# A change to a kernel

A Trainium2 kernel in raw Bass. Each change is traced through the code before it is run; then its result is given, and at the end why.

## The inputs

From the reference program:

~~~python
D_MODEL = 2048
BATCH = 1
SEQ = 256
DEPTH = 1
GRID_W = 64
MIX_WIDTH = D_MODEL
NA_WIDTH = D_MODEL // 4
NA_HEAD_DIM = 64
NA_HEADS = NA_WIDTH // NA_HEAD_DIM
NA_WIN_ROWS = 8
NA_WIN_COLS = 16
RW_WIDTH = 3 * D_MODEL // 8
RW_HEAD_DIM = 64
RW_HEADS = RW_WIDTH // RW_HEAD_DIM
DECAY_LORA = 64
ICLR_LORA = 64
GATE_LORA = 128
RET_WIDTH = MIX_WIDTH - NA_WIDTH - RW_WIDTH
RET_HEAD_DIM = 128
RET_HEADS = RET_WIDTH // RET_HEAD_DIM
RET_CHUNK = 128
NA_IN_COLS = 3 * NA_WIDTH
RW_IN_COLS = 3 * RW_WIDTH + 2 * DECAY_LORA + 2 * ICLR_LORA + GATE_LORA
RET_IN_COLS = 4 * RET_WIDTH
IN_COLS = NA_IN_COLS + RW_IN_COLS + RET_IN_COLS
D_FF = 4 * D_MODEL
NORM_EPS = 1e-6
LNX_EPS = 64e-5
kernel_name = 'hybrid_natten_rwkv7_retention_encoder'
_drawn_inputs = setup_inputs
def setup_inputs(seed: int = 0) -> dict:
    key = jax.random.key(seed)
    ks = jax.random.split(key, 24)
    f32 = jnp.float32
    def nrm(k, shape, scale):
        return jax.random.normal(k, shape, f32) * scale
    def gain(k, shape, base=1.0):
        return base + 0.05 * jax.random.normal(k, shape, f32)
    return {
        'x': nrm(ks[0], (BATCH, SEQ, D_MODEL), 1.0),
        'pre_mix_g': gain(ks[1], (DEPTH, D_MODEL)),
        'w_in': nrm(ks[2], (DEPTH, D_MODEL, IN_COLS), D_MODEL ** -0.5),
        'na_rpb': nrm(ks[3], (DEPTH, NA_HEADS, 2 * NA_WIN_ROWS - 1, 2 * NA_WIN_COLS - 1), 0.5),
        'rw_mu_prev': jax.random.uniform(ks[4], (DEPTH, RW_IN_COLS), f32, 0.0, 0.5),
        'rw_mu_next': jax.random.uniform(ks[5], (DEPTH, RW_IN_COLS), f32, 0.0, 0.5),
        'rw_w0': jax.random.uniform(ks[6], (DEPTH, 2, RW_WIDTH), f32, -4.0, 1.0),
        'rw_w2': nrm(ks[7], (DEPTH, 2, DECAY_LORA, RW_WIDTH), 0.5 * DECAY_LORA ** -0.5),
        'rw_a0': nrm(ks[8], (DEPTH, 2, RW_WIDTH), 0.5),
        'rw_a2': nrm(ks[9], (DEPTH, 2, ICLR_LORA, RW_WIDTH), 0.5 * ICLR_LORA ** -0.5),
        'rw_k_k': gain(ks[10], (DEPTH, RW_WIDTH), 0.85),
        'rw_k_a': gain(ks[11], (DEPTH, RW_WIDTH), 1.0),
        'rw_r_k': nrm(ks[12], (DEPTH, RW_HEADS, RW_HEAD_DIM), 0.1),
        'rw_g2': nrm(ks[13], (DEPTH, GATE_LORA, RW_WIDTH), GATE_LORA ** -0.5),
        'rw_lnx_g': gain(ks[14], (DEPTH, RW_WIDTH)),
        'rw_lnx_b': nrm(ks[15], (DEPTH, RW_WIDTH), 0.02),
        'w_out': nrm(ks[16], (DEPTH, MIX_WIDTH, D_MODEL), MIX_WIDTH ** -0.5),
        'post_mix_g': gain(ks[17], (DEPTH, D_MODEL)),
        'pre_mlp_g': gain(ks[18], (DEPTH, D_MODEL)),
        'w_up': nrm(ks[19], (DEPTH, D_MODEL, D_FF), D_MODEL ** -0.5),
        'w_down': nrm(ks[20], (DEPTH, D_FF, D_MODEL), D_FF ** -0.5),
        'post_mlp_g': gain(ks[21], (DEPTH, D_MODEL)),
    }
def setup_inputs(seed=0):
    import zlib
    import numpy as np
    out = dict(_drawn_inputs(seed))
    spreads = {}
    factors = {'rw_w2': 2.84, 'rw_k_k': 4.04, 'rw_lnx_b': 5.356}
    for name, (base, spread) in spreads.items():
        noise = np.random.default_rng([zlib.crc32(name.encode()), seed]).standard_normal(out[name].shape)
        drawn = base * np.exp(spread * noise) if base else spread * noise
        out[name] = __import__('jax').numpy.asarray(drawn.astype(out[name].dtype))
    for name, factor in factors.items():
        out[name] = (out[name] * factor).astype(out[name].dtype)
    return out
~~~

## The kernel

This version passes the check below. Parts that the changes do not touch are left out, as marked.

~~~python
from contextlib import ExitStack
import math
import numpy as np
import concourse.bass as bass
from concourse import mybir
ALU = mybir.AluOpType
ACT = mybir.ActivationFunctionType
F32 = mybir.dt.float32
F32R = mybir.dt.float32r
AX_X = mybir.AxisListType.X
P = 128
T = 256
# ... lines 13 to 25 left out
C = 64
NC = T // C
LEVELS = [2, 4, 8, 16, 32]
EPS, LNX_EPS = 1e-6, 64e-5
DECAY = math.exp(-0.5)
# ... lines 31 to 59 left out
KEY_GAPS = 4
TURN_GAPS, TAIL_GAPS = KEY_GAPS + 2 * len(LEVELS), 3 * NC
# ... lines 62 to 89 left out
    table, at = {}, 0
# ... lines 91 to 94 left out
CST, CST_N = offsets(("ident", P), ("ones", P), ("bm", 4 * P), ("off", (len(LEVELS) + 1) * C), ("eye", C), ("keep", T))
LATE, LATE_N = offsets(("flip", P), ("win", GRID_W), ("cos", T), ("sin", T))
def constants():
# ... lines 98 to 119 left out
    off = np.stack([(j // (2 * m) == t // (2 * m)) & (j // m != t // m) for m in [1] + LEVELS], 1)
# ... lines 121 to 138 left out
def layer(nc, x, pre_mix_g, w_in, na_rpb, rw_mu_prev, rw_mu_next, rw_w0, rw_w2, rw_a0, rw_a2, rw_k_k, rw_k_a,
          rw_r_k, rw_g2, rw_lnx_g, rw_lnx_b, w_out, post_mix_g, pre_mlp_g, w_up, w_down, post_mlp_g,
          cst_d, late_d, decay_d, out):
    with ExitStack() as ctx:
# ... lines 143 to 163 left out
        bank = [psum[:, b] for b in range(8)]
# ... lines 165 to 201 left out
        cs = cut(X2, T)
        ce = cut(X2 + 256, T)
        e_inc = cut(X2 + 512, T)
# ... lines 205 to 215 left out
        gs = cut(GS, 2, C)
        state = cut(GS + 128, 2, C)
# ... lines 218 to 223 left out
        ar, bms, az, bkt, uv, ec = [], [], [], [], [], []
        for q, at in enumerate((Q0, Q1)):
            ar.append(cut(at, 2, NC, 3 * C))
            bms.append(cut(at + 1536, 4 * NC, P))
# ... lines 228 to 230 left out
            ec.append(small[:, 16 + 8 * q:24 + 8 * q].rearrange("p (d c) -> p d c", d=2))
# ... lines 232 to 273 left out
        q_s = cut(W_ + 4352, T)
        sts = cut(BK, TT, T)
        junk = cut(BK + 512, TT, P)
        v_tok = cut(BK + 768, TT, P)
        y_f = cut(1536, RET_CT, T)
        silu_s = cut(0, RET_CT, T)
        o_all = cut(LATE_W, RET_CT, TT, P)
        y_na = cut(X2 + 1536, NA_T // 3, T)
        u = cut(0, FF_T, T)
        x1 = cut(16384, TT, D)
        gains = cut(20480, D)
        relu_t = cut(22528, 2, 512)
        o_sb = cut(0, TT, D)
        y_sb = cut(0, TT, D)
        square_out = cut(8192, 2, TT, 2, HALF)
        token_scale = cut(23552, T)
        eps = small[:, 240:241]
        s = {n: sem(n) for n in (
            "x_in", "x_in_next", "ident_in", "consts_in", "vec_in", "lora_in", "g2_in", "bias_in", "table_in", "decay_in", "gain_in", "x_again", "out_written",
            "eps_set", "ss_done", "sq_done", "rs_done", "xn_ready", "xt_done", "h_hi", "h_lo",
            "vec_t", "vec_ready", "coef_ready",
            "hi_half", "lo_half", "gemm_half", "bank_free", "pad_free", "zs_ready",
# ... lines 296 to 302 stand in the diff
            "pt_done", "pt_ready", "o_done", "p_scaled", "y_na_ready",
            "silu_sig", "silu_ready", "gate_drained", "rot_in", "qk_ready", "vt_done", "v_tok_ready", "st_done", "st_ready",
            "ro_done", "ro_ready", "ret_ms", "ret_root", "ret_rs", "on_ready", "ont_done", "yf_ready", "y_hi", "y_lo", "yss_done", "ypart_done", "yroot_done", "yrs_done", "x1_ready", "hss_done", "hpart_done", "hroot_done", "hrs_done", "scale_done", "scale_ready", "up_scaled", "half_copied", "held_free",
            "relu_free", "uhi_done", "ulo_done", "o_ready",
            "dve_step")}
        raw_in = [sem(f"raw_in{r}") for r in range(RAW)]
        block = ctx.enter_context(nc.Block())
        def link(eng, counter, name, ins):
            counter[0] += 1
            ins.then_inc(s[name], 1)
            eng.wait_ge(s[name], counter[0])
        def run(pieces):
            for piece in pieces:
                piece()
        def nothing():
            pass
        def stage_a(gap, feed, tilde, products, level, chunk, starts, closing=(), tail=()):
            def turn(t):
                p = t % 2
                steps = [step for n in range(NC) for step in chunk(t - 1, 1 - p, n)] if t else [nothing] * 3 * NC
                early, between, behind = [()] * KEY_GAPS, [()] * 5, [()] * 5
                if t < RW_CT - 1:
# ... lines 325 to 327 left out
                    between = [(tl[1],), (), (), (), (tl[4],)]
# ... lines 329 to 335 left out
                products(t, p, steps[:KEY_GAPS], early)
                for n in range(len(LEVELS)):
                    level(t, p, n, steps[KEY_GAPS + 2 * n:KEY_GAPS + 2 * n + 2], between[n], behind[n])
# ... lines 339 to 342 left out
            for n in range(DENSE_GAPS):
                gap()
                if n in starts:
                    run(named[starts[n]])
            for t in range(RW_CT):
                turn(t)
            for n in range(NC):
                g, u, state = chunk(RW_CT - 1, 1, n)
# ... lines 351 to 353 left out
                run(closing[2 + 2 * n:4 + 2 * n])
                gap()
                state()
                run(tail[n:n + 1])
# ... lines 358 to 379 left out
        def backwards(tile, at):
            tokens = tile[:, at:at + GRID_W]
            steps = [list(pair) for pair in tokens.ap]
            last, count = steps[-1]
            return bass.AP(tensor=tokens.tensor, offset=tokens.offset + last * (count - 1),
                           ap=steps[:-1] + [[-last, count]])
# ... lines 386 to 414 left out
        def new_columns(matrix, d, n):
            axes = " ".join("pn"[:len(matrix.shape) - 1])
            split = matrix.rearrange(f"{axes} (b s t) -> {axes} b s t", s=2, t=LEVELS[n])
            return split[:, :, d] if len(matrix.shape) == 2 else split[:, :, :, d]
        def packed(view, n):
            axes = " ".join("pn"[:len(view.shape) - 1])
            return view.rearrange(f"{axes} (b t) -> {axes} b t", t=LEVELS[n])
        def raw_landed(eng, h):
            eng.wait_ge(raw_in[h % RAW], 16 * (h // RAW + 1))
        def chunks(view):
            return view.rearrange("p (c t) -> p c t", t=C)
# ... lines 426 to 485 left out
        def _(pool):
# ... lines 487 to 491 left out
            def feed(t):
                return [nothing] * 4
            def tilde(t, p):
# ... lines 495 to 504 left out
                def bonus():
                    pool.wait_ge(s["kd_ready"], 2 * t + 2)
                    pool.wait_ge(s["vb_done"], t)
                    pool.tensor_tensor(tmp, kd[:, 0], kd[:, 1], ALU.add).then_inc(s["kd_summed"], 1)
                    pool.tensor_copy(vst, zv[:, t]).then_inc(s["v_copied"], 1)
                def queries(d):
# ... lines 511 to 514 left out
                    a_ = ar[p][:, d]
                    pool.tensor_tensor(a_[:, :, 0:C], chunks(kkn), chunks(e_exc), ALU.mult)
                    pool.tensor_tensor(a_[:, :, C:2 * C], chunks(zr[:, t]), chunks(e_inc), ALU.mult).then_inc(
# ... lines 518 to 521 left out
                return [first, nothing, bonus_and_queries, lambda: key_rate(1), nothing, lambda: queries(1), nothing]
            def products(t, p, steps, early):
# ... lines 524 to 527 left out
                def first_inverse(d):
                    pool.wait_ge(s["bm_ready"], 4 * t + (2 * d + 2))
                    half = slice(d * NC, (d + 1) * NC)
                    if d == 0:
                        pool.wait_ge(s["query_ready"], 2 * t + 2)
                        for e in range(2):
                            h = slice(e * C, e * C + C)
                            last = pool.tensor_tensor(p1s[h, half], bms[p][h, e * NC:(e + 1) * NC, h],
# ... lines 536 to 540 left out
                    pool.tensor_tensor(zt[:, half], p1s[:, half], eye.unsqueeze(1).broadcast_to([P, NC, C]),
                                       ALU.add).then_inc(s["zt_first"], 1)
# ... lines 543 to 548 left out
                steps[0]()
                run(early[0])
# ... lines 551 to 553 left out
                for n in range(1, KEY_GAPS):
                    steps[n]()
                    run(early[n])
            def level(t, p, n, steps, between, behind):
                run(steps)
                run(between)
                run(behind)
            def chunk(b, q, n):
                def decay_state():
                    pool.wait_ge(s["s_ready"], 3 * b + n)
                    for d in range(2):
                        c = n if d == 0 else NC - 1 - n
                        last = pool.tensor_scalar(state_dec[:, d], state[:, d], ec[q][:, d, c:c + 1], None, ALU.mult)
                    last.then_inc(s["dec_ready"], 1)
                return decay_state if n in (1, 2) else nothing, nothing, nothing
            stage_a(nothing, feed, tilde, products, level, chunk, STARTS)
# ... lines 570 to 572 left out
            for h in range(NA_HEADS):
                b_h = bias[:, h].rearrange("p t (r c) -> p (t r) c", c=GRID_W)
                pool.tensor_tensor(b_h, b_h, win, ALU.add).then_inc(s["bias_ready"], 1)
            pool.wait_ge(s["y_added"], 2 * RW_CT)
# ... lines 577 to 596 left out
        def _(dve):
# ... lines 598 to 614 left out
            nxt(dve.tensor_scalar(small[:, 64:64 + RW_T], vect("mup"), -1.0, 1.0, ALU.mult, ALU.add))
            dve.tensor_tensor(small[:, 64:64 + RW_T], small[:, 64:64 + RW_T], vect("mun"), ALU.subtract).then_inc(
                s["coef_ready"], 1)
            dve.tensor_scalar(small[:, 32:32 + RW_CT], vect("ka"), -1.0, 1.0, ALU.mult, ALU.add)
# ... lines 619 to 632 left out
            def shift(g):
                tiles = group_tiles(g)
                dve.wait_ge(s["bank_free"], g + 1)
                for mu, at in (("mup", 0), ("mun", 2)):
                    for j, n in enumerate(tiles):
                        ct = RW_ORDER[n]
                        z = z_of(ct)
                        last = dve.scalar_tensor_tensor(z, zpad[:, g % 2, j, at:at + T], vect(mu)[:, ct:ct + 1], z,
                                                        ALU.mult, ALU.add)
# ... lines 642 to 667 left out
            def feed(t):
# ... lines 669 to 672 left out
                    nxt(dve.tensor_scalar(kk_ss, kk_ss, 1e-12, None, ALU.max))
                    nxt(dve.reciprocal(kk_ss, kk_ss))
                    dve.scalar_tensor_tensor(kkn, zk[:, t], small[:, 48 + t:49 + t], kk_ss, ALU.mult,
                                             ALU.mult).then_inc(s["kk_ready"], 1)
                return [nothing] * 3 + [kk_norm]
            def tilde(t, p):
                r_i = zr[:, t]
                def sums(d):
                    s_i = sig_w[:, d]
                    if t == 0 and d == 0:
                        dve.wait_ge(s["consts_in"], 16)
                    dve.wait_ge(s["lora_free"], 4 * t + (3 - 2 * d))
                    dve.wait_ge(s["exp_ready"], 6 * t + 3 * d)
                    dve.tensor_tensor_scan(cs, keep, s_i, 0.0, ALU.mult, ALU.add).then_inc(s["cum_ready"], 1)
                    dve.wait_ge(s["cum_ready"], 5 * t + (2 * d + 1))
                    if d == 0:
                        dve.tensor_tensor(ce, cs, s_i, ALU.subtract).then_inc(s["cum_ready"], 1)
                    else:
                        dve.tensor_tensor(chunks(ce), chunks(cs)[:, :, C - 1:C].broadcast_to([P, NC, C]), chunks(cs),
                                          ALU.subtract).then_inc(s["cum_ready"], 1)
                        dve.wait_ge(s["cum_ready"], 5 * t + 4)
# ... lines 694 to 701 stand in the diff
                    dve.scalar_tensor_tensor(k_[:, :, 0:C], chunks(bn), -1.0, chunks(e_inv), ALU.mult, ALU.mult)
                    dve.tensor_tensor(k_[:, :, C:2 * C], chunks(kd[:, d]), chunks(e_inv), ALU.mult).then_inc(
                        s["tilde_ready"], 1)
                return [nothing, lambda: sums(0), nothing, lambda: keys(0), lambda: sums(1), nothing, lambda: keys(1)]
            def products(t, p, steps, early):
                r_i, v_i = zr[:, t], zv[:, t]
                def bonus():
                    dve.wait_ge(s["kd_summed"], t + 1)
                    dve.scalar_tensor_tensor(tmp, tmp, vect("rk")[:, t:t + 1], r_i, ALU.mult, ALU.mult).then_inc(
                        s["bonus_in"], 1)
                def mask_products(d):
                    dve.wait_ge(s["bm_done"], 2 * t + (d + 1))
                    for e in range(2):
                        dve.tensor_tensor(bms[p][:, (2 * d + e) * NC:(2 * d + e + 1) * NC],
                                          bank[4 + e].rearrange("p (c t) -> p c t", t=P),
                                          bm_mask[:, d, e].unsqueeze(1).broadcast_to([P, NC, P]),
                                          ALU.mult).then_inc(s["bm_ready"], 1)
                def first_inverse(d):
                    half = slice(d * NC, (d + 1) * NC)
                    if d:
                        dve.wait_ge(s["bm_ready"], 4 * t + 4)
                        for e in range(2):
                            h, o = slice(e * C, e * C + C), slice((1 - e) * C, (2 - e) * C)
                            last = dve.tensor_tensor(p1s[o, half], bms[p][h, (2 + e) * NC:(3 + e) * NC, h],
# ... lines 726 to 738 left out
                steps[0]()
                gap()
                run(early[0])
# ... lines 742 to 744 left out
                steps[1]()
                first_transposed(0)
                gap()
                run(early[1])
                take_bonus()
                first_transposed(1)
                steps[2]()
                gap()
                run(early[2])
                steps[3]()
                gap()
                run(early[3])
            def level(t, p, n, steps, between, behind):
                def take_p(d):
                    half, new = slice(d * NC, (d + 1) * NC), slice(d * C // 2, (d + 1) * C // 2)
                    dve.wait_ge(s["p1_done"], 10 * t + (2 * n + d + 1))
                    p_ps = bank[4 + d][:, 0:T // 2].rearrange("p (n t) -> p n t", t=C // 2)
                    if n < len(LEVELS) - 1:
                        wide = [P, NC, C // 2 // LEVELS[n], LEVELS[n]]
                        dve.tensor_tensor(packed(p1s[:, half, new], n), packed(p_ps, n),
                                          new_columns(off[:, n + 1], d, n).unsqueeze(1).broadcast_to(wide),
                                          ALU.mult).then_inc(s["p1_ready"], 1)
                        return
                    dve.scalar_tensor_tensor(p1s[:, half, new], p_ps, off[:, n + 1, d * C // 2:d * C // 2 + 1],
                                             eye[:, new].unsqueeze(1).broadcast_to([P, NC, C // 2]), ALU.mult,
                                             ALU.add).then_inc(s["p1_ready"], 1)
                def take_q(d):
                    if n == len(LEVELS) - 1:
                        return
                    half = slice(d * NC, (d + 1) * NC)
                    dve.wait_ge(s["q_done"], 10 * t + (2 * n + d + 1))
# ... lines 776 to 781 stand in the diff
                    else:
                        transposed(zt, zd, d, "zt_ready")
                take_p(0)
                take_p(1)
                run(steps[:1])
                gap()
                run(between)
# ... lines 789 to 802 stand in the diff
                        s["u_high"], 1)
                def new_state():
                    if n == NC - 1:
                        return
                    dve.wait_ge(s["s_done"], 3 * b + (n + 1))
                    if n:
                        dve.wait_ge(s["dec_ready"], 2 * b + n)
                    for d in range(2):
                        c = n if d == 0 else NC - 1 - n
                        new = bank[3][:, d * C:(d + 1) * C]
                        if n == 0:
                            last = dve.tensor_scalar(state[:, d], new, ec[q][:, d, c:c + 1], None, ALU.mult)
                        else:
                            last = dve.scalar_tensor_tensor(state[:, d], new, ec[q][:, d, c:c + 1], state_dec[:, d],
                                                            ALU.mult, ALU.add)
                    last.then_inc(s["s_ready"], 1)
                def add_y():
                    if n < 2:
                        return
                    dve.wait_ge(s["y_done"], 4 * b + (n + 1))
# ... lines 823 to 834 stand in the diff
                mean, rstd = small[:, 96:96 + N][:, cols], small[:, 128:128 + N][:, cols]
                sq = ysq[:, cols]
                wide = [P, (tiles.stop - tiles.start) * NC, C]
                def sums():
                    dve.wait_ge(s["y_added"], 2 * tiles.stop)
                    nxt(dve.tensor_reduce(mean, y, AX_X, ALU.add))
                def centre():
                    nxt(dve.tensor_scalar(mean, mean, -1.0 / C, None, ALU.mult))
                    nxt(dve.tensor_tensor(y, y, mean.unsqueeze(2).broadcast_to(wide), ALU.add))
                def squares():
                    dve.wait_ge(s["bkt_done"], RW_CT)
                    nxt(dve.tensor_tensor(sq, y, y, ALU.mult))
                def variance():
                    nxt(dve.tensor_reduce(rstd, sq, AX_X, ALU.add))
                def mean_square():
                    dve.tensor_scalar(rstd, rstd, 1.0 / C, LNX_EPS, ALU.mult, ALU.add).then_inc(s["ln_ms"], 1)
                def scale():
                    dve.wait_ge(s["ln_root"], count)
                    nxt(dve.reciprocal(rstd, rstd))
                    dve.tensor_tensor(y, y, rstd.unsqueeze(2).broadcast_to(wide), ALU.mult).then_inc(s["ln_ready"], 1)
                return [sums, centre, squares, variance, mean_square, scale]
            N = RW_CT * NC
            stage_a(gap, feed, tilde, products, level, chunk, STARTS, closing=norm_steps(slice(0, RW_CT - 1), 1))
            gap()
            def take_turned(t):
                dve.wait_ge(s["yt_done"], t // 2 + 1)
                dve.tensor_scalar(y_rw[:, t], yt_bank[t // 2][:, (t % 2) * T:(t % 2 + 1) * T], vect("lg")[:, t:t + 1],
                                  vect("lb")[:, t:t + 1], ALU.mult, ALU.add).then_inc(s["yt_taken"], 1)
# ... lines 863 to 869 left out
            dve.wait_ge(s["y_added"], 2 * RW_CT)
            scale_q(0)
            run(norm_steps(slice(RW_CT - 1, RW_CT), 2))
# ... lines 873 to 878 left out
            def maxima(i):
# ... lines 880 to 882 left out
                dve.tensor_tensor(sx.rearrange("p e t k -> p e (t k)"), psum[:, 2:4],
                                  bias[:, 2 * i:2 * i + 2].rearrange("p e t k -> p e (t k)"), ALU.add).then_inc(
# ... lines 885 to 891 left out
            def summed_recurrence():
                dve.wait_ge(s["yt_taken"], RW_CT)
                dve.tensor_tensor(y_rw, y_rw, zr, ALU.add).then_inc(s["y_rw_sum"], 1)
# ... lines 895 to 898 left out
            def rotate(i):
# ... lines 900 to 908 left out
                dve.tensor_tensor(qk, qk, qk_cos, ALU.add).then_inc(s["qk_ready"], 1)
# ... lines 910 to 928 left out
            def mean_of_heads(first, end):
                ss = small[:, 176 + TT * first:176 + TT * end]
                dve.wait_ge(s["ro_ready"], 3 * end)
                dve.tensor_scalar(ss, ss, 1.0 / P, EPS, ALU.mult, ALU.add).then_inc(s["ret_ms"], 1)
# ... lines 933 to 1002 left out
            def gained(stage, t, between=nothing):
# ... lines 1004 to 1007 left out
                between()
# ... lines 1009 to 1014 left out
            def add_half(dst, t, j, rs, name):
                cols = slice(j * HALF, (j + 1) * HALF)
                dve.scalar_tensor_tensor(dst[:, t, cols], y_sb[:, t, cols], rs, x1[:, t, cols], ALU.mult,
                                         ALU.add).then_inc(s[name], 1)
# ... lines 1019 to 1042 left out
            def sum_halves(q):
# ... lines 1044 to 1046 left out
                dve.tensor_tensor(r, halves[:, :, 1], r, ALU.add).then_inc(s["bank_free"], 1)
# ... lines 1048 to 1069 left out
        def _(act):
# ... lines 1071 to 1078 left out
            for t in range(TT):
# ... lines 1080 to 1082 left out
                act.activation(small[:, 4 + t:5 + t], small[:, t:t + 1], ACT.Sqrt, bias=eps, scale=1.0 / D).then_inc(
                    s["sq_done"], 1)
            act.wait_ge(s["vec_ready"], 1)
            def split_h(gain, blocks=range(KT)):
                for k in blocks:
                    act.wait_ge(s["xt_done"], gain[1] + k + 1)
                    act.activation(act_hi[:, k], bank[2 + k % 6][:, 0:T], ACT.Copy,
                                   scale=vect(gain[0])[:, k:k + 1]).then_inc(s["h_hi"], 1)
            def hi(h):
                raw_landed(act, h)
                slot_free(act, h)
                act.activation(by_half(h, high(h)), by_pair(h, raw[:, h % RAW]), ACT.Copy).then_inc(s["hi_half"], 1)
# ... lines 1095 to 1098 left out
            def to_zs(g):
# ... lines 1100 to 1103 left out
                act.activation(zpad[:, g % 2, 0:len(tiles), 1:T + 1], ps.rearrange("p (a t) -> p a t", t=T), ACT.Copy)
                for j, n in enumerate(tiles):
                    ct = RW_ORDER[n]
                    last = act.activation(z_of(ct), ps[:, j * T:(j + 1) * T], ACT.Copy, scale=small[:, 64 + ct:65 + ct])
                last.then_inc(s["bank_free"], 1)
            def to_nr(g):
# ... lines 1110 to 1123 left out
                act.activation(cut(nr_at(j), 2 * T), bank[6 + g % 2], ACT.Copy).then_inc(s["bank_free"], 1)
# ... lines 1125 to 1141 left out
            def feed(t):
                def square():
                    act.wait_ge(s["pad_free"], 3 + GROUP_OF[K_(t)])
                    act.wait_ge(s["kk_summed"], t)
                    act.activation(kk_sq, zk[:, t], ACT.Square, scale=vect("kk")[:, t:t + 1]).then_inc(s["kk_sqd"], 1)
# ... lines 1147 to 1153 left out
                def lora():
                    act.wait_ge(s["cum_ready"], 5 * t)
                    act.wait_ge(s["kb_ready"], 2 * t)
                    act.wait_ge(s["lora_done"], t + 1)
                    for d in (1, 0):
                        for n, (dst, bias_name) in enumerate(((sig_w, "w0"), (rate, "a0"))):
                            act.activation(dst[:, d], bank[LORA_BANK[d]][:, n * T:(n + 1) * T], ACT.Sigmoid,
                                           bias=vect(bias_name)[:, d * RW_CT + t:d * RW_CT + t + 1]).then_inc(
                                s["lora_free"], 1)
                    if t == RW_CT - 1:
                        act.wait_ge(s["pad_free"], 2 + RW_GROUPS)
                        act.activation(z_gd, z_gd, ACT.Sigmoid)
                return [square, root, lora, nothing]
            def tilde(t, p):
                def key_scales():
                    act.wait_ge(s["kd_summed"], t)
                    act.wait_ge(s["tilde_ready"], 2 * t)
                    act.wait_ge(s["lora_free"], 4 * t + 4)
                    for e in range(2):
                        act.activation(kd[:, e], rate[:, e], ACT.Identity, bias=small[:, 32 + t:33 + t],
                                       scale=vect("ka")[:, t:t + 1]).then_inc(s["kd_scaled"], 1)
                def decays(d):
                    act.wait_ge(s["cum_ready"], 5 * t + (3 * d + 2))
                    act.wait_ge(s["query_ready"], 2 * t + d)
                    if d == 1:
# ... lines 1179 to 1184 stand in the diff
                    act.wait_ge(s["query_ready"], 2 * t + (d + 1))
                    for v in (ar[p][:, d], bk[:, d]):
                        last = act.activation(v[C:P, :, 2 * C:3 * C], v[C:P, :, 0:C], ACT.Copy)
                    last.then_inc(s["again_ready"], 1)
                return [key_scales, lambda: decays(0), nothing, lambda: again(0), lambda: decays(1), nothing,
                        lambda: again(1)]
            def products(t, p, steps, early):
                steps[0]()
                gap()
                run(early[0])
                steps[1]()
                gap()
                run(early[1])
                act.wait_ge(s["vb_done"], t + 1)
                uv_d = uv[p].rearrange("p (d c) e v -> p d c e v", d=2)
                v_ps = bank[2][:, 0:T].rearrange("p (c v) -> p c v", v=C)
                for d in range(2):
                    act.activation(uv_d[C:P, d, :, 0, :], v_ps[C:P], ACT.Copy)
                    last = act.activation(uv_d[0:C, d, :, 1, :], v_ps[0:C], ACT.Copy)
                last.then_inc(s["v_taken"], 1)
                act.wait_ge(s["bkt_done"], t + 1)
                for e in range(2):
                    act.activation(bkt[p][:, e], bank[4 + e].rearrange("p (n k) -> p n k", k=C), ACT.Copy).then_inc(
                        s["bkt_ready"], 1)
                steps[2]()
                gap()
                run(early[2])
                steps[3]()
                gap()
                run(early[3])
            def level(t, p, n, steps, between, behind):
                def take_inverse(d):
                    act.wait_ge(s["q_done"], 10 * t + (2 * n + d + 1))
                    act.activation(az[p][:, d * NC:(d + 1) * NC],
                                   bank[4 + d][:, T:2 * T].rearrange("p (n t) -> p n t", t=C),
# ... lines 1220 to 1238 stand in the diff
                                   ACT.Copy).then_inc(s["u_low"], 1)
                def y():
                    if n >= 2:
                        return
# ... lines 1243 to 1250 stand in the diff
                act.wait_ge(s["ln_ms"], count)
                part = rstd[:, tiles.start * NC:tiles.stop * NC]
                act.activation(part, part, ACT.Sqrt).then_inc(s["ln_root"], 1)
            def take_gate(n):
                act.wait_ge(s["gate_done"], n + 1)
                act.activation(gate[:, 2 * n:2 * n + 2].rearrange("p a t -> p (a t)"), gate_bank[n], ACT.Copy).then_inc(
                    s["gate_ready"], 1)
            stage_a(gap, feed, tilde, products, level, chunk, STARTS,
                    closing=[nothing] * 5 + [lambda: root(slice(0, RW_CT - 1), 1)],
                    tail=[lambda n=n: take_gate(n) for n in range(3)])
            for t in range(TT):
                act.wait_ge(s["vna_done"], t + 1)
                act.wait_ge(s["y_added"], 2 * RW_CT)
                act.activation(v_na[:, t], bank[t], ACT.Copy).then_inc(s["vna_ready"], 1)
            gap()
            root(slice(RW_CT - 1, RW_CT), 2)
            gap()
            def gate_heads(first, end):
                part = first // 4
                ss = small[:, 176 + TT * first:176 + TT * end]
                drained(act, NA_T + 3 * RET_CT + end - 1)
# ... lines 1272 to 1276 left out
            def head_of(n):
# ... lines 1278 to 1289 left out
                act.activation(act_hi[:, k], src, ACT.Copy).then_inc(s["y_hi"], 1)
            def weights(i):
                act.wait_ge(s["mx_ready"], i + 1)
                for e in range(2):
                    for t in range(TT):
                        n = 2 * e + t
                        act.activation(sx[:, e, t], sx[:, e, t], ACT.Exp, bias=small[:, 160 + n:161 + n],
                                       accum_out=small[:, 164 + n:165 + n]).then_inc(s["p_ready"], 1)
            def turn(i):
# ... lines 1299 to 1301 left out
                act.activation(v_tok, bank[5][:, 0:T].rearrange("p (t v) -> p t v", t=TT), ACT.Copy).then_inc(
# ... lines 1303 to 1306 left out
                if attend:
# ... lines 1308 to 1312 left out
                    for h in range(T // GRID_W):
                        last = act.activation(y_na[:, i, h * GRID_W:(h + 1) * GRID_W], backwards(bank[1], h * GRID_W),
                                              ACT.Copy)
# ... lines 1316 to 1324 left out
                act.activation(o_all[:, i].rearrange("p t v -> p (t v)"), bank[5][:, T:2 * T],
                               ACT.Copy).then_inc(s["ro_ready"], 1)
# ... lines 1327 to 1343 left out
            def half_squares(j, src, out, base, rs, count, sums_done, part_done, root_done):
# ... lines 1345 to 1347 left out
                if j == 0:
                    act.activation(rs, total, ACT.Identity, bias=eps, scale=1.0 / D).then_inc(s[part_done], 1)
                else:
                    act.wait_ge(s[part_done], count + 1)
                    act.activation(rs, total, ACT.Sqrt, bias=rs, scale=1.0 / D).then_inc(s[root_done], 1)
# ... lines 1353 to 1373 left out
            for k in range(KT):
# ... lines 1375 to 1377 left out
                act.activation(act_hi[:, k], norm_place(k), ACT.Copy, scale=vect("g2")[:, k:k + 1]).then_inc(s["h_hi"], 1)
# ... lines 1379 to 1384 left out
            act.activation(token_scale, bank[7][:, 0:T], ACT.Copy).then_inc(s["scale_ready"], 1)
            def copy_halves(q):
# ... lines 1387 to 1389 left out
                act.activation(relu_t[:, q % 2].rearrange("p (n t) -> p n t", n=2), halves[:, :, 0], ACT.Copy).then_inc(
# ... lines 1391 to 1395 left out
            def u_split(m):
                act.wait_ge(s["relu_free"], 3 + m // 2)
                act.wait_ge(s["gemm_half"], DOWN_H - 1 if m < U_RING else DOWN_H + 2 * (m - U_RING) + 2)
                act.activation(u_hi[:, m % U_RING], u[:, m], ACT.Copy).then_inc(s["uhi_done"], 1)
# ... lines 1400 to 1411 left out
        def _(pe):
# ... lines 1413 to 1462 left out
            def feed(t):
# ... lines 1464 to 1482 left out
                return [nothing, kk_sum, lora, nothing]
            def tilde(t, p):
                return [nothing] * 7
            def products(t, p, steps, early):
                def key_products(d):
                    pe.wait_ge(s["tilde_ready"], 2 * t + (d + 1))
                    pe.wait_ge(s["query_ready"], 2 * t + (d + 1))
                    pe.wait_ge(s["again_ready"], 2 * t + (d + 1))
                    for c in range(NC):
                        for e in range(2):
                            h = slice(e * C, e * C + C)
                            last = pe.matmul(bank[4 + e][:, c * P:(c + 1) * P], bk[h, d, c, e * C:e * C + P],
                                             ar[p][h, d, c, e * C:e * C + P], start=True, stop=True)
# ... lines 1496 to 1508 left out
                pe.wait_ge(s["z_ready"], 2 * t)
                key_products(0)
                steps[0]()
                gap()
                run(early[0])
                pe.wait_ge(s["bm_ready"], 4 * t + 2)
                key_products(1)
                steps[1]()
                gap()
                run(early[1])
# ... lines 1519 to 1527 left out
                steps[2]()
                gap()
                run(early[2])
                steps[3]()
                gap()
                run(early[3])
# ... lines 1534 to 1536 left out
            def level(t, p, n, steps, between, behind):
                final = n == len(LEVELS) - 1
# ... lines 1539 to 1544 left out
                def make_p():
                    pe.wait_ge(s["zd_ready"], 10 * t + (2 * n + 2))
                    for m, d, e, h, to in tiles():
                        dst = packed(bank[4 + d][to, m * C // 2:(m + 1) * C // 2], n)
                        src = new_columns(zd[h, d * NC + m], d, n)
                        last = pe.matmul(dst, bms[p][h, (2 * d + e) * NC + m, h], src, start=True, stop=True)
                        if m == NC - 1 and e == 1:
                            last.then_inc(s["p1_done"], 1)
                def make_q():
                    if n == 0:
                        pe.wait_ge(s["zt_first"], 2 * t + 2)
                    else:
                        pe.wait_ge(s["zt_ready"], 8 * t + 2 * n)
                    pe.wait_ge(s["p1_ready"], 10 * t + (2 * n + 2))
                    if final:
                        pe.wait_ge(s["unit_set"], 2 * t + 2)
                    for m, d, e, h, at in tiles():
                        if not final:
                            last = pe.matmul(bank[4 + d][h, T + m * C // 2:T + (m + 1) * C // 2], zt[at, d * NC + m],
                                             p1s[at, d * NC + m, d * C // 2:(d + 1) * C // 2], start=True, stop=True)
                        else:
                            last = pe.matmul(bank[4 + d][h, T + m * C:T + (m + 1) * C], p1s[at, d * NC + m],
                                             zt[at, d * NC + m], start=True, stop=True)
                        if m == NC - 1 and e == 1:
                            last.then_inc(s["q_done"], 1)
                make_p()
                run(steps[:1])
                gap()
                run(between)
                make_q()
                run(steps[1:])
# ... lines 1576 to 1582 stand in the diff
                    slot = (0, 1) if m < 2 else (1, 0)
                    for d in range(2):
# ... lines 1585 to 1591 stand in the diff
                def g():
                    if n in (0, 3):
                        pe.wait_ge(s["y_added"], 2 * b + n // 3)
                    else:
                        pe.wait_ge(s["y_copied"], 2 * b + n)
                    if n == 0:
                        pe.wait_ge(s["z_ready"], 2 * b + 2)
                    if n == 0:
                        pe.wait_ge(s["v_taken"], b + 1)
                        last = v_part(0)
                    if n:
                        pe.wait_ge(s["s_ready"], 3 * b + n)
                        pe.wait_ge(s["v_part"], 3 * b + n)
# ... lines 1605 to 1616 stand in the diff
                            last = pe.matmul(bank[3][h, d * C:(d + 1) * C], az[q][h, d * NC + cd[d]], gs[h, at[d]],
                                             start=True, stop=True)
                    last.then_inc(s["u_done"], 1)
                    if n:
# ... lines 1621 to 1627 stand in the diff
                def state_and_y():
                    pe.wait_ge(s["u_low"], 4 * b + (n + 1))
                    pe.wait_ge(s["u_high"], 4 * b + (n + 1))
                    if n < NC - 1:
                        for d in range(2):
                            for e in range(2):
                                last = pe.matmul(bank[3][e * C:(e + 1) * C, d * C:(d + 1) * C],
                                                 bkt[q][:, e, d * NC + cd[d]], uv[q][:, d * NC + cd[d], e],
                                                 start=True, stop=True)
                        last.then_inc(s["s_done"], 1)
# ... lines 1638 to 1644 stand in the diff
                return g, u, state_and_y
            def gate_products(n):
                pe.wait_ge(s["g2_in"], 16)
                for t in range(2 * n, 2 * n + 2):
                    last = pe.matmul(gate_bank[n][:, (t % 2) * T:(t % 2 + 1) * T], g2s[:, t * P:(t + 1) * P], z_gd,
                                     start=True, stop=True)
                last.then_inc(s["gate_done"], 1)
            def turn_y(tiles):
                for t in tiles:
                    for c in range(NC):
                        for e in range(2):
                            h, o = slice(e * C, e * C + C), slice((1 - e) * C, (2 - e) * C)
                            at = (t % 2) * T + c * C
                            last = pe.matmul(yt_bank[t // 2][h, at:at + C], zk[o, t, c * C:(c + 1) * C], ident[o, o],
                                             start=True, stop=True)
                    if t % 2:
                        last.then_inc(s["yt_done"], 1)
            def turn_first():
                pe.wait_ge(s["gate_ready"], 2)
                pe.wait_ge(s["ln_ready"], 1)
                turn_y(range(0, RW_CT - 2))
# ... lines 1666 to 1668 left out
            pe.wait_ge(s["y_added"], 2 * RW_CT)
# ... lines 1670 to 1854 left out
~~~

## The check

Each version is built for the chip and then run in the instruction-level simulator with its race detector on. The run must end, and the outputs must be finite and agree with the reference within bounds. A version can fail by a data race, a semaphore race, a deadlock, NaN or inf, wrong values, a read of memory that it has not written, or a refusal by the build. The simulator fills memory that was never written with NaN and refuses most reads of bytes that still belong to an earlier tile.

## Change 1, to the kernel above

~~~diff
--- before.py
+++ after.py
@@ -296,7 +296,7 @@
             "lora_done", "lora_free", "wd_ready", "quarter_done", "kk_sqd", "kk_summed", "kk_root", "kk_ready",
             "cum_ready", "exp_ready", "kb_ready", "bonus_in", "kd_scaled", "kd_ready", "kd_summed", "v_copied", "tilde_ready", "again_ready", "bm_done",
             "bkt_done", "vb_done", "bm_ready", "bkt_ready", "v_taken", "bonus_out", "query_ready", "zd_ready", "zt_ready", "zt_first", "unit_set", "p0_low", "p0_high",
-            "p1_done", "v_part", "p1_ready", "q_done", "z_ready", "gy_done", "g_low", "g_high", "u_done", "u_low", "u_high",
+            "p1_done", "v_part", "p1_ready", "q_done", "z_ready", "gy_done", "g_ready", "u_done", "u_low", "u_high",
             "s_done", "s_ready", "dec_ready", "y_done", "y_copied", "y_added",
             "ln_ms", "ln_root", "ln_ready", "gate_done", "gate_ready", "yt_done", "yt_taken", "y_rw_sum", "y_rw_ready",
             "bias_ready", "vna_done", "vna_ready", "q_ready", "sc_done", "biased", "mx_ready", "p_ready", "rinv_ready",
@@ -694,8 +694,6 @@
                         dve.tensor_tensor(cs, ce, s_i, ALU.add).then_inc(s["cum_ready"], 1)
                 def keys(d):
                     dve.wait_ge(s["exp_ready"], 6 * t + (3 * d + 3))
-                    last_t = C - 1 if d == 0 else 0
-                    dve.tensor_copy(ec[p][:, d], chunks(e_inc)[:, :, last_t])
                     dve.wait_ge(s["kd_ready"], 2 * t + (d + 1))
                     dve.wait_ge(s["kb_ready"], 2 * t + (d + 1))
                     k_ = bk[:, d]
@@ -776,6 +774,9 @@
                     q_ps = bank[4 + d][:, T:T + T // 2].rearrange("p (n t) -> p n t", t=C // 2)
                     z_new = new_columns(zd[:, half], d, n)
                     dve.tensor_tensor(z_new, packed(q_ps, n), z_new, ALU.add).then_inc(s["zd_ready"], 1)
+                def turn_q(d):
+                    if n == len(LEVELS) - 1:
+                        return
                     dve.wait_ge(s["zd_ready"], 10 * t + (2 * (n + 1) + d + 1))
                     if d:
                         crossed(zt, zd, "zt_ready")
@@ -789,14 +790,13 @@
                 take_q(0)
                 take_q(1)
                 run(steps[1:])
+                turn_q(0)
+                turn_q(1)
                 gap()
                 run(behind)
             def chunk(b, q, n):
-                gy = [bank[e][:, 0:2 * C].rearrange("p (d v) -> p d v", d=2) for e in range(2)]
+                g_ps, y_ps = (bank[e][:, 0:2 * C].rearrange("p (d v) -> p d v", d=2) for e in range(2))
                 both = slice(n, 2 * NC - n, 2 * NC - 1 - 2 * n)
-                def g():
-                    dve.wait_ge(s["gy_done"], 4 * b + (n + 1))
-                    dve.tensor_copy(gs[C:P], gy[1][C:P]).then_inc(s["g_high"], 1)
                 def u():
                     dve.wait_ge(s["u_done"], 4 * b + (n + 1))
                     dve.tensor_copy(uv[q][C:P, both, 1], bank[3][C:P, 0:2 * C].rearrange("p (d v) -> p d v", d=2)).then_inc(
@@ -823,12 +823,11 @@
                     dve.wait_ge(s["y_copied"], 2 * b + 2)
                     y_i = chunks(zk[:, b])
                     order = slice(NC - 1 - n, n + 1, 2 * n - NC + 1)
-                    dve.tensor_tensor(y_i[0:C, order], gy[1][0:C], y_i[0:C, order], ALU.add)
-                    dve.tensor_tensor(y_i[C:P, order], gy[0][C:P], y_i[C:P, order], ALU.add).then_inc(s["y_added"], 1)
+                    dve.tensor_tensor(y_i[:, order], y_ps, y_i[:, order], ALU.add).then_inc(s["y_added"], 1)
                 def state_and_y():
                     new_state()
                     add_y()
-                return g, u, state_and_y
+                return nothing, u, state_and_y
             def norm_steps(tiles, count):
                 cols = slice(tiles.start * NC, tiles.stop * NC)
                 y = zk.rearrange("p i (c v) -> p (i c) v", v=C)[:, cols]
@@ -1179,6 +1178,11 @@
                         act.wait_ge(s["tilde_ready"], 2 * t + 1)
                     act.activation(e_inc, cs, ACT.Exp, scale=-DECAY).then_inc(s["exp_ready"], 1)
                     act.activation(e_exc, ce, ACT.Exp, scale=-DECAY).then_inc(s["exp_ready"], 1)
+                    last_t = C - 1 if d == 0 else 0
+                    if t >= 2:
+                        act.wait_ge(s["dec_ready"], 2 * (t - 1))
+                        act.wait_ge(s["s_ready"], 3 * (t - 1))
+                    act.activation(ec[p][:, d], chunks(cs)[:, :, last_t], ACT.Exp, scale=-DECAY)
                     act.activation(e_inv, cs, ACT.Exp, scale=DECAY).then_inc(s["exp_ready"], 1)
                 def again(d):
                     act.wait_ge(s["tilde_ready"], 2 * t + (d + 1))
@@ -1220,19 +1224,22 @@
                                    ACT.Copy).then_inc(s["z_ready"], 1)
                 run(steps[:1])
                 gap()
-                run(between)
                 if n == len(LEVELS) - 1:
                     take_inverse(0)
                     take_inverse(1)
-                run(steps[1:])
+                    run(steps[1:])
+                    run(between)
+                else:
+                    run(between)
+                    run(steps[1:])
                 gap()
                 run(behind)
             def chunk(b, q, n):
-                gy = [bank[e][:, 0:2 * C].rearrange("p (d v) -> p d v", d=2) for e in range(2)]
+                g_ps, y_ps = (bank[e][:, 0:2 * C].rearrange("p (d v) -> p d v", d=2) for e in range(2))
                 both = slice(n, 2 * NC - n, 2 * NC - 1 - 2 * n)
                 def g():
                     act.wait_ge(s["gy_done"], 4 * b + (n + 1))
-                    act.activation(gs[0:C], gy[0][0:C], ACT.Copy).then_inc(s["g_low"], 1)
+                    act.activation(gs, g_ps, ACT.Copy).then_inc(s["g_ready"], 1)
                 def u():
                     act.wait_ge(s["u_done"], 4 * b + (n + 1))
                     act.activation(uv[q][0:C, both, 0], bank[3][0:C, 0:2 * C].rearrange("p (d v) -> p d v", d=2),
@@ -1243,8 +1250,7 @@
                     act.wait_ge(s["y_done"], 4 * b + (n + 1))
                     y_i = chunks(zk[:, b])
                     order = slice(n, NC - n, NC - 1 - 2 * n)
-                    act.activation(y_i[0:C, order], gy[1][0:C], ACT.Copy)
-                    act.activation(y_i[C:P, order], gy[0][C:P], ACT.Copy).then_inc(s["y_copied"], 1)
+                    act.activation(y_i[:, order], y_ps, ACT.Copy).then_inc(s["y_copied"], 1)
                 return g, u, y
             rstd = small[:, 128:128 + RW_CT * NC]
             def root(tiles, count):
@@ -1576,7 +1582,7 @@
                 gap()
                 run(behind)
             def chunk(b, q, n):
-                gy = [bank[e][:, 0:2 * C].rearrange("p (d v) -> p d v", d=2) for e in range(2)]
+                g_ps, y_ps = (bank[e][:, 0:2 * C].rearrange("p (d v) -> p d v", d=2) for e in range(2))
                 cd = (n, NC - 1 - n)
                 at = (0, 1) if n < 2 else (1, 0)
                 def v_part(m):
@@ -1585,7 +1591,7 @@
                         c = (m, NC - 1 - m)[d]
                         for e in range(2):
                             h, o = slice(e * C, e * C + C), slice((1 - e) * C, (2 - e) * C)
-                            last = pe.matmul(gy[e][h, slot[d]], bms[q][o, (2 * d + e) * NC + c, h],
+                            last = pe.matmul(g_ps[h, slot[d]], bms[q][o, (2 * d + e) * NC + c, h],
                                              uv[q][o, d * NC + c, e], start=d == 0, stop=m == 0,
                                              skip_group_check=True)
                     return last
@@ -1605,12 +1611,11 @@
                         for d in range(2):
                             for e in range(2):
                                 h = slice(e * C, e * C + C)
-                                last = pe.matmul(gy[e][h, at[d]], ar[q][h, d, cd[d], 2 * e * C:2 * e * C + C], state[h, d],
+                                last = pe.matmul(g_ps[h, at[d]], ar[q][h, d, cd[d], 2 * e * C:2 * e * C + C], state[h, d],
                                                  start=False, stop=True, skip_group_check=True)
                     last.then_inc(s["gy_done"], 1)
                 def u():
-                    pe.wait_ge(s["g_low"], 4 * b + (n + 1))
-                    pe.wait_ge(s["g_high"], 4 * b + (n + 1))
+                    pe.wait_ge(s["g_ready"], 4 * b + (n + 1))
                     for d in range(2):
                         for e in range(2):
                             h = slice(e * C, e * C + C)
@@ -1621,7 +1626,7 @@
                         for d in range(2):
                             for e in range(2):
                                 h, o = slice(e * C, e * C + C), slice((1 - e) * C, (2 - e) * C)
-                                pe.matmul(gy[e][o, at[d]], ar[q][h, d, cd[d], C:2 * C], state[h, d], start=d == 0,
+                                pe.matmul(y_ps[o, at[d]], ar[q][h, d, cd[d], C:2 * C], state[h, d], start=d == 0,
                                           stop=False, skip_group_check=True)
                     if n < NC - 1:
                         v_part(n + 1).then_inc(s["v_part"], 1)
@@ -1638,7 +1643,7 @@
                     for d in range(2):
                         for e in range(2):
                             o = slice((1 - e) * C, (2 - e) * C)
-                            last = pe.matmul(gy[e][o, at[d]], bms[q][:, (2 * d + e) * NC + cd[d], o],
+                            last = pe.matmul(y_ps[o, at[d]], bms[q][:, (2 * d + e) * NC + cd[d], o],
                                              uv[q][:, d * NC + cd[d], e], start=n == 0 and d == 0, stop=True,
                                              skip_group_check=True)
                     last.then_inc(s["y_done"], 1)
~~~

### Trace

1. The hunks, in diff order:
   - Names: `g_low`, `g_high` become `g_ready`.
   - DVE `keys`: the copy of `e_inc` columns into `ec[p][:, d]` is removed.
   - DVE `level`: the turning part of `take_q` becomes `turn_q`, run after `steps[1:]`; touches `zd`, `zt`, `zd_ready`, `zt_ready`.
   - DVE `chunk`: `gy` becomes `g_ps` (bank 0) and `y_ps` (bank 1). `g` is dropped, and `add_y` is one instruction.
   - ACT `decays`: waits on `dec_ready` and `s_ready` for t >= 2, then an Exp from `cs` into `ec[p][:, d]`.
   - ACT `level`: order of `between` and `steps[1:]` at the final level.
   - ACT `chunk`: `g` copies all of `gs`; `y` is one copy.
   - PE `chunk`: `v_part`, state products and y products go to `g_ps` or `y_ps`; `u` waits on `g_ready`.

2. Semaphore rename. ACT increments `g_ready` once per chunk, `then_inc(s["g_ready"], 1)`. PE waits `4 * b + (n + 1)`: block 0 gives 1, 2, 3, 4 and block 5 ends at 24 (RW_CT = 768/128 = 6). The counts match.

3. Does writing both halves of `gs` on ACT race with PE reads? PE `u(n)` reads `gs[h, at[d]]`. The next ACT write waits `gy_done` 4b + n + 2, which a later PE matmul increments, and the Trainium skill's TensorE page says matmuls complete in program order. Closed.

4. PSUM flags. `v_part` writes `g_ps[h]`, rows `o`, with `start=d == 0`. For e = 0 that clears quadrants 0-1 of bank 0, for e = 1 quadrants 2-3. Slot d = 1 then finds clear bits and overwrites, and the state products accumulate. The y products write `y_ps[o]` in bank 1, with the start on d = 0 only (at n = 0 in `state_and_y`, otherwise in `u`). No start hits quadrants holding another open group. Two row tiles now share a bank but use different quadrants; the `bank[3][h, ...]` product in `u` has that form too, and the skill's PSUM page measures the error only within one bank × quadrant.

5. Are banks 0 and 1 free when rewritten? `v_part(n + 1)` sits in PE `u(n)` behind `g_ready`, so ACT has finished reading bank 0. Bank 1 at n = 1 and 2 sits behind `y_copied` 2b + 1 and 2b + 2, at n = 3 behind `y_added` 2b + 1, and at the next block's n = 0 behind `y_added` 2(b + 1). Each is the last reader of bank 1. Closed.

6. Merged y operands. The old code read `gy[1][0:C]` for the lower half and `gy[0][C:P]` for the upper, the `o` halves of e = 1 and e = 0. Both are now in `y_ps`. `order` on ACT is chunks 0,3 for n = 0 and 1,2 for n = 1. On DVE it is 1,2 for n = 2 and 0,3 for n = 3, where `at = (1, 0)` puts d = 0 in slot 1. Shapes are [P, 2, C] on each side. DVE takes one PSUM input. Values hold.

7. `turn_q`. `take_q(0)` and `take_q(1)` bring `zd_ready` to 10t + 2(n + 1) + 2, if the base matches the unchanged wait, so both `turn_q` waits are met. Could `steps[1:]`, now ahead of the turns, need `zt_ready`? PE runs its own `steps[1:]` directly after `make_q` of this level, before `make_q` of the next level asks for `zt_ready`. No cycle there. PE's reads of `zt` at this level end before `q_done`, on which `take_q` waits for both d. Closed.

8. The ec value. `e_inc` is `Exp(-DECAY * cs)`, so `Exp` of `chunks(cs)[:, :, last_t]` gives the same number. For d = 1 ACT waits `cum_ready` 5t + 5, after the last rewrite of `cs`. The `e_inv` increment follows on ACT's FIFO and DVE `keys` waits on it. Readers lie behind that.

9. Buffer reuse of `ec[p]`. Block t' and block t' - 2 share it. Readers of block t' - 2 are Pool `decay_state` (two `dec_ready` per block) and DVE `new_state` (three `s_ready` per block). After block t' - 2 the totals are 2(t' - 1) and 3(t' - 1), exactly the added waits. The overwrite is therefore safe. Question: can ACT reach those counts from where `decays(0)` stands in its queue?

10. Position. In `turn(t)`, steps are those of `chunk(t - 1, 1 - p, n)`: indices 0..11 are g0,u0,y0,g1,u1,y1,g2,u2,y2,g3,u3,y3. `products` takes 0..3. `level` n takes `KEY_GAPS + 2 * n` and the next, so level 0 has 4,5, level 1 has 6,7, level 2 has 8,9. The line `between = [(tl[1],), (), (), (), (tl[4],)]` under `if t < RW_CT - 1` puts `tl[1]`, ACT's `decays(0)`, in level 0. The binding of `tl` is left out; the guard and the lookahead fit only the tilde of tile t + 1, since this turn's `products(t, p, ...)` has already consumed tile t's keys and queries.

11. Turn 0: t' = 1, so the `if t >= 2` waits are skipped. Turn 1: t' = 2, and ACT meets `act.wait_ge(s["dec_ready"], 2)` and `act.wait_ge(s["s_ready"], 3)` in level 0. ACT's order there is `run(steps[:1])` (u1), `gap()`, `run(between)`, and only then `run(steps[1:])` (y1). The diff's reordering applies only at the final level, where `steps[12:14]` is empty anyway.

12. Who can raise `s_ready` to 3? Block 0 supplies three increments, for n = 0, 1, 2. The third is behind `dve.wait_ge(s["s_done"], 3)`. PE raises that after `pe.wait_ge(s["u_low"], 3)`. `u_low` 3 comes from ACT's u2, index 7, in level 1. Even before it, PE's u(2) waits `g_ready` 3, from ACT's g2, index 6. Both lie behind the blocked wait in ACT's own in-order stream. `s_ready` can reach 2 and no more.

13. Could `dec_ready` 2 be met? Pool needs `s_ready` 2 for n = 2, which u1 allows, so that wait passes. The `s_ready` wait does not. The removed DVE copy sat in `keys` (`tl[3]`), absent from the printed `between` list, and reads and writes of `ec` on DVE shared that queue; the new write moved to `tl[1]`, ahead of the readers it waits for.

14. Weighing. Bank remapping, y copies, `g_ready` and `turn_q` hold. The cycle ACT `s_ready` >= 3 → DVE `new_state` n = 2 → PE `s_done` → ACT u2 is independent of timing and is met in turn 1, before any output is written. Only an unseen reassignment of `between` or an unusual `tl` could avoid it. The forecast is a deadlock.

Verdict before the run: it deadlocks (chance of passing: 4 in 100).

### Result

The version deadlocked.

~~~text
DeadlockException: Deadlock detected!
simulate(): machine quiescent with 17 timeline(s) still parked — deadlock:
  core 0 I-169: parked on SemWait { wait: SyncWait { sync_type: semaphore, id: 125, ant_name: Some("lo_half"), wait_mode: sem_ge_imm, wait_value: Some(55), wait_reg: None }, receive_overhead_ns: 0 }
  core 0 I-1888: parked on SemWait { wait: SyncWait { sync_type: semaphore, id: 165, ant_name: Some("q_done"), wait_mode: sem_ge_imm, wait_value: Some(13), wait_reg: None }, receive_overhead_ns: 7 }
  core 0 I-4479: parked on SemWait { wait: SyncWait { sync_type: semaphore, id: 173, ant_name: Some("s_ready"), wait_mode: sem_ge_imm, wait_value: Some(3), wait_reg: None }, receive_overhead_ns: 8 }
[cut]
~~~

## Trying a fix

Steps 11 and 12 found it: I-4479, parked on `s_ready` at 3, is the wait in `decays(0)` for tile 2. `q_done` 13 is DVE's level 1 of turn 1. The repair must write `ec` later; `decays(1)`, in `between[4]`, follows every ACT chunk step.

~~~diff
--- before.py
+++ after.py
@@ -298,5 +298,5 @@
             "bkt_done", "vb_done", "bm_ready", "bkt_ready", "v_taken", "bonus_out", "query_ready", "zd_ready", "zt_ready", "zt_first", "unit_set", "p0_low", "p0_high",
             "p1_done", "v_part", "p1_ready", "q_done", "z_ready", "gy_done", "g_ready", "u_done", "u_low", "u_high",
-            "s_done", "s_ready", "dec_ready", "y_done", "y_copied", "y_added",
+            "s_done", "s_ready", "dec_ready", "ec_read", "y_done", "y_copied", "y_added",
             "ln_ms", "ln_root", "ln_ready", "gate_done", "gate_ready", "yt_done", "yt_taken", "y_rw_sum", "y_rw_ready",
             "bias_ready", "vna_done", "vna_ready", "q_ready", "sc_done", "biased", "mx_ready", "p_ready", "rinv_ready",
@@ -1177,11 +1177,13 @@
                     if d == 1:
                         act.wait_ge(s["tilde_ready"], 2 * t + 1)
+                        if t >= 2:
+                            act.wait_ge(s["dec_ready"], 2 * (t - 1))
+                            act.wait_ge(s["s_ready"], 3 * (t - 1))
+                        act.activation(ec[p][:, 0], chunks(e_inc)[:, :, C - 1], ACT.Copy).then_inc(s["ec_read"], 1)
+                        act.wait_ge(s["ec_read"], t + 1)
                     act.activation(e_inc, cs, ACT.Exp, scale=-DECAY).then_inc(s["exp_ready"], 1)
                     act.activation(e_exc, ce, ACT.Exp, scale=-DECAY).then_inc(s["exp_ready"], 1)
-                    last_t = C - 1 if d == 0 else 0
-                    if t >= 2:
-                        act.wait_ge(s["dec_ready"], 2 * (t - 1))
-                        act.wait_ge(s["s_ready"], 3 * (t - 1))
-                    act.activation(ec[p][:, d], chunks(cs)[:, :, last_t], ACT.Exp, scale=-DECAY)
+                    if d == 1:
+                        act.activation(ec[p][:, 1], chunks(cs)[:, :, 0], ACT.Exp, scale=-DECAY)
                     act.activation(e_inv, cs, ACT.Exp, scale=DECAY).then_inc(s["exp_ready"], 1)
                 def again(d):
~~~

At level 4 ACT has issued all twelve steps of block t - 2, so 2(t - 1) and 3(t - 1) are reachable. Direction 0 is copied from `e_inc` before ACT overwrites it, guarded by `ec_read`; direction 1 still comes from `cs`. `u_low` of the next block follows both writes. `ec_read` brings the semaphore total back to its earlier count. The remaining risk is a second fault in the bank remapping or the reordered levels. Chance of passing: 86 in 100.

The patched version passed the check.

The run confirms the later place: both `ec` writes in `decays(1)` end the deadlock. It is a cure; the patched version was not run on a chip. That `tl[4]` follows block t - 2 rests on the left-out binding of `tl`. The `dec_ready` wait is more than needed, since `new_state` at n = 2 takes it before raising `s_ready`. Given up are direction 0's Exp from `cs` and `e_inc`'s freedom from `ec_read`. No run tested `ec_read` alone.

## Why change 1 failed

A wait on an in-order engine must not ask for a count that needs work queued behind it on that engine. The rule follows from the code: the third `s_ready` increment of block 0 needs ACT's u2. The skill's strict FIFO for ScalarE makes it bind on a chip, which would hang too. Before the change DVE copied `ec` in `keys`, on the queue of `new_state`, whose own `dec_ready` wait covered Pool's reads. That the copy came after `new_state` at n = 2 rests on the left-out places of `tl[3]` and `tl[6]`, and on the pass of that version.

The trace in hindsight. The forecast was right, by the right cause. Steps 10 to 12 decided it.

Step 4 is false in "Two row tiles now share a bank but use different quadrants": `v_part` reads rows `o` and the state product rows `h`, and both write `g_ps[h]`, the same quadrants. Waits separate them, `pe.wait_ge(s["v_part"], 3 * b + n)` among them, which the step did not name.

Step 10 rested on the left-out binding of `tl`; the message bears its reading out, and so does the pass of the patched version. PE's `g` for n = 2 comes before `make_q` of level 1 and waits for `y_copied` 2, which the y1 of step 11 supplies; so `q_done` does not reach 13. PE's own wait for `s_ready` 3, in `g` for n = 3, lies behind that and is not I-4479.

To carry over. When a wait is added on an in-order engine, or moved earlier in its queue, list what that engine still has queued behind it, and check that none of it is needed to raise the semaphore to the awaited count.
